# A change to a kernel

A Trainium2 kernel in raw Bass. Each change is traced through the code before it is run; then its result is given, and at the end why.

## The inputs

From the reference program:

~~~python
D_MODEL = 2048
BATCH = 1
SEQ = 256
DEPTH = 1
HEAD_DIM = 128
N_HEADS = D_MODEL // HEAD_DIM
N_HEADS_SB = N_HEADS // 2
N_HEADS_DIL = N_HEADS - N_HEADS_SB
D_SB = N_HEADS_SB * HEAD_DIM
D_DIL = N_HEADS_DIL * HEAD_DIM
QKV_WIDTH = 3 * (D_SB + D_DIL)
DILATED_BRANCHES = ((128, 1), (512, 4), (2048, 16))
QUERY_BLOCK = 128
D_FF = 5504
CONV_WIDTH = 3
ROPE_THETA = 10000.0
RMS_EPS = 1e-6
MIX_WIDTH = D_MODEL
LRU_WIDTH = MIX_WIDTH // 2
GMLP_WIDTH = MIX_WIDTH - LRU_WIDTH
IN_WIDTH = 2 * LRU_WIDTH + 2 * GMLP_WIDTH
LRU_HEADS = 8
LRU_HEAD_DIM = LRU_WIDTH // LRU_HEADS
CONV_WIDTH_2 = 4
CONV_LEFT = 2
LRU_C = 8.0
GMLP_HEADS = 8
GMLP_HEAD_DIM = GMLP_WIDTH // GMLP_HEADS
CHUNK = 128
PEER_HEADS = 8
PEER_KEYS = 128
PEER_EXPERTS = PEER_KEYS * PEER_KEYS
PEER_TOPK = 16
PEER_QDIM = 256
PEER_HALF = PEER_QDIM // 2
PEER_BLOCK = 128
EPS = 1e-6
_drawn_inputs = setup_inputs
def setup_inputs(seed=0):
    out = dict(first_inputs(seed))
    for name, value in second_inputs(seed + 1).items():
        if name != "x":
            out[name + "_2"] = value
    return out
def setup_inputs(seed=0):
    import zlib
    import numpy as np
    out = dict(_drawn_inputs(seed))
    spreads = {}
    factors = {'mix_norm_g_2': 3.428,
     'lru_b_a_2': 32.302,
     'lru_b_x_2': 8.0,
     'gmlp_ln_g_2': 35.243,
     'gmlp_ln_b_2': 38.586,
     'ffn_norm_g_2': 30.168,
     'final_norm_g_2': 8.019,
     'conv_b_2': 2.908,
     'gmlp_b_s_2': 3.747}
    for name, (base, spread) in spreads.items():
        noise = np.random.default_rng([zlib.crc32(name.encode()), seed]).standard_normal(out[name].shape)
        drawn = base * np.exp(spread * noise) if base else spread * noise
        out[name] = __import__('jax').numpy.asarray(drawn.astype(out[name].dtype))
    for name, factor in factors.items():
        out[name] = (out[name] * factor).astype(out[name].dtype)
    return out
~~~

## The kernel

This version passes the check below. Parts that the changes do not touch are left out, as marked.

~~~python
import concourse.bass as bass
from concourse import mybir
import numpy as np
F32 = mybir.dt.float32
F32R = mybir.dt.float32r
U32 = mybir.dt.uint32
F16 = mybir.dt.float16
ALU = mybir.AluOpType
ACT = mybir.ActivationFunctionType
AX = mybir.AxisListType
D = 2048
T = 256
TS = 32
TD = T - TS
# ... lines 15 to 23 left out
RANGES = [(0, 43), (43, 86), (86, 128)]
NI = 43
# ... lines 26 to 47 left out
NP = _p
# ... lines 49 to 55 left out
for _u in range(NP // 2):
# ... lines 57 to 59 left out
ROWS = 128 * TS // 128
# ... lines 61 to 63 left out
SLOT = {p - P_U[0]: k for k, p in enumerate(sorted(PLACES))}
assert len(SLOT) == 2 * NROW + 1
def half(tb):
# ... lines 67 to 72 stand in the diff
        self.h, self.l = self.hl[:, 0, :, :], self.hl[:, 1, :, :]
def build(nc, A, out):
    sems = {}
    def S(name):
        if name not in sems:
            sems[name] = nc.alloc_semaphore("s_" + name)
        return sems[name]
    def at(name, kb, shape, dt=F32):
        return nc.alloc_sbuf_tensor_at(name, shape, dt, offset=BASE + int(kb * KB))
    RA, RB, RC = 78, 110, 142
# ... lines 83 to 86 left out
    ident = at("ident", 72, [128, 128])
# ... lines 88 to 92 left out
    st = at("st", 75.5, [128, 256])
    eps, one = cst[:, 0:1], cst[:, 1:2]
    warm = at("warm", RB + 30, [128, 128])
    XA, XB = Mat(at, "XA", RA), Mat(at, "XB", RB)
    ps = nc.alloc_psum_tensor("ps", [128, 8, 512], F32)
    bank = [ps[:, i, :] for i in range(8)]
    gp = at("gp", RC, [128, D])
    tmp0 = at("tmpx", RB, [128, 2, D])
    vt = at("vt", RC, [128, 2, D])
    QK = at("QK", RC + 16, [128, 4, 2, T])
    am_sb = at("am_sb", RC + 24, [128, 384])
    am_dl = at("am_dl", RC + 25.5, [128, 384])
    mul_dl = at("mul_dl", RC + 27, [128, 384])
    cosT = at("cosT", RC + 28.5, [128, T])
# ... lines 107 to 113 stand in the diff
    fo = at("fo", RC, [128, 2, D])
    g2 = at("g2", RC + 24, [128, D])
    junk1 = at("junk", RC + 32, [128, 2, 512])
    junkx1, junkf1 = at("junkx", RC + 36, [128, 2, 512]), at("junkf", RC + 40, [128, 512])
    tmp1 = at("tmp2", RB, [128, 2, D])
    Y = Mat(at, "Y", RB, NF)
    up = [at(f"up{i}", RB + 94 + i, [128, T]) for i in range(3)]
    acc = [at(f"acc{i}", RB + 86 + i, [128, T]) for i in range(8)]
# ... lines 122 to 124 left out
    junk2 = at("junk2", RB + 86, [128, 2, 512])
    junkx2, junkf2 = at("junkx2", RB + 90, [128, 2, 512]), at("junkf2", RB + 94, [128, 512])
# ... lines 127 to 144 left out
    SG = NI * TD / 256
# ... lines 146 to 157 left out
    yT = [at("yT0", 8, [128, 8, TD]), at("yT1", o + 10.25, [128, 8, TD])]
# ... lines 159 to 176 left out
    S_BUSY = int((SG - 16) * 256 / TD)
    xd = nc.dram_tensor("x_mid", [2, 128, D], F32)
    xr = at("xr", RA, [128, 2, D])
# ... lines 180 to 185 stand in the diff
        tiles += [A[name][i] for i in range(n)]
    for a, b in RANGES:
# ... lines 188 to 198 left out
    def split_hi(e, g):
# ... lines 200 to 204 left out
        if g >= NQ:
            e.wait_ge(S("piece"), g - NQ + 2)
        e.copy(hiR[:, r:r + 2, :], raw[n % NR][:, q:q + 2, :]).then_inc(S("hi"), 1)
# ... lines 208 to 219 left out
    def wide(e, g, q, X, dst, nt):
        wait_piece(e, g)
        hi, lo = hiR[:, g % NQ, :], loR[:, g % NQ, :]
        both = dst[:, 0:2 * nt].rearrange("p (a t) -> p a t", a=2)
# ... lines 224 to 228 left out
        m.then_inc(S("piece"), 1)
    def stationary(e, g, q, X, dst):
# ... lines 231 to 238 left out
        m.then_inc(S("piece"), 1)
    def moving(e, g, xh, xl, dsts, first, last):
        wait_piece(e, g)
        hi, lo = hiR[:, g % NQ, :], loR[:, g % NQ, :]
        for tb in range(2):
# ... lines 244 to 247 left out
        m.then_inc(S("piece"), 1)
# ... lines 249 to 255 left out
    def dve_norm_scale(e, i, q):
        if q == 0:
            e.wait_ge(S(norm_load[i][0]), norm_load[i][1])
        for tb in range(2):
            if i in (1, 2):
                e.wait_ge(S("xb"), 8 * (i - 1) + 2 * q + tb + 1)
            e.scalar_tensor_tensor(norm_tmp[i][:, tb, quarter(q)], x[:, tb, quarter(q)], norm_rs[i][:, tb:tb + 1],
                                   norm_gain[i][:, quarter(q)], ALU.mult, ALU.mult).then_inc(S("ntmp"), 1)
    def pe_norm_turn(e, i, q):
        for tb in range(2):
# ... lines 266 to 274 left out
        for tb in range(2):
# ... lines 276 to 279 left out
        for tb in tbs:
# ... lines 281 to 292 left out
    def pe_norm_first(e, i, b):
        pe_keep(e, i, 0, b)
        if i == 0:
            e.wait_ge(S("ident"), 16)
# ... lines 297 to 304 left out
    def dve_root(e, n, ss):
        e.wait_ge(S("sqrt"), n + 1)
        e.reciprocal(ss[:, 4:6], ss[:, 2:4]).then_inc(S("rs"), 1)
        e.wait_ge(S("rs"), n + 1)
    def dve_sum_parts(e, n, col):
        e.reduce_sum(st[:, col + 8:col + 10], st[:, col:col + 8].rearrange("p (a b) -> p a b", a=2),
# ... lines 311 to 317 stand in the diff
    def dve_out_evac(e, i, fb, end):
        cs = quarter(fb)
        if fb == 0:
            e.wait_ge(S(out_load[i][0]), out_load[i][1])
        e.wait_ge(S("piece"), end)
        e.tensor_tensor(out_fo[i][:, 1, cs], bank[out_banks[i][fb][1]][:, :], out_gain[i][:, cs],
                        ALU.mult).then_inc(S("fo"), 1)
        e.wait_ge(S("fsq"), 8 * i + 2 * fb + 1)
        e.tensor_tensor(out_fo[i][:, 0, cs], bank[out_banks[i][fb][0]][:, :], out_gain[i][:, cs],
                        ALU.mult).then_inc(S("fo"), 1)
    def act_out_square(e, i, fb):
        for tb in range(2):
# ... lines 330 to 334 left out
            e.activation(out_junk[i][:, tb, :], bank[out_banks[i][fb][tb]][:, :], ACT.Square,
                         accum_out=st[:, c:c + 1]).then_inc(S("fsq"), 1)
# ... lines 337 to 339 left out
    def dve_cross(e, i, fb):
        cs = quarter(fb)
        if i:
            e.wait_ge(S("xb"), 8)
        for tb in (1, 0):
# ... lines 345 to 348 left out
            e.scalar_tensor_tensor(junkx[i][:, tb, :], x[:, tb, cs], 2.0, out_fo[i][:, tb, cs], ALU.mult, ALU.mult,
                                   accum_out=st[:, c:c + 1]).then_inc(S("sxf"), 1)
    def act_cross(e, i, fb):
        for tb in (1, 0):
# ... lines 353 to 357 left out
            e.activation(junkf[i][:, :], out_fo[i][:, tb, quarter(fb)], ACT.Square,
                         accum_out=st[:, c:c + 1]).then_inc(S("sff"), 1)
    def dve_x_new(e, i, q, tb):
        cs, r = quarter(q), out_col[i] + 12 + tb
        e.scalar_tensor_tensor(x[:, tb, cs], out_fo[i][:, tb, cs], st[:, r:r + 1], x[:, tb, cs], ALU.mult,
                               ALU.add).then_inc(S("xb"), 1)
    def dve_branch(e, i, end):
# ... lines 365 to 376 left out
        for tb in range(2):
            r = st[:, col + 12 + tb:col + 13 + tb]
            e.scalar_tensor_tensor(st[:, c + 20 + tb:c + 21 + tb], st[:, c + 18 + tb:c + 19 + tb], r,
                                   st[:, c + 16 + tb:c + 17 + tb], ALU.mult, ALU.add).then_inc(S("quad"), 1)
        for tb in range(2):
            r = st[:, col + 12 + tb:col + 13 + tb]
            e.wait_ge(S("quad"), 5 * i + tb + 2)
            e.scalar_tensor_tensor(st[:, col + 24 + tb:col + 25 + tb], st[:, c + 20 + tb:c + 21 + tb], r,
                                   sum_x[i][:, tb:tb + 1], ALU.mult, ALU.add).then_inc(S("quad"), 1)
# ... lines 386 to 392 left out
        for tb in range(2):
# ... lines 394 to 404 left out
    def act_branch(e, i, end):
        col = out_col[i]
        e.wait_ge(S("piece"), end)
# ... lines 408 to 420 left out
    def act_sqrt_table(e, n):
        e.activation(st[:, 250 + n:251 + n], cst[:, 1:2], ACT.Sqrt)
    CROSS_AT = [36, 42, 54]
    def values(e, dst, probs, c):
        vs = slice(c * 128, (c + 1) * 128)
        e.matmul(dst[:, 0:128], vt[:, 0, vs], probs[:, 0:128], start=True, stop=True)
        e.matmul(dst[:, 128:256], vt[:, 0, vs], probs[:, 128:256], start=True, stop=False)
        return e.matmul(dst[:, 128:256], vt[:, 1, vs], probs[:, 256:384], start=False, stop=True)
    def pe_attention(e, s):
# ... lines 430 to 448 stand in the diff
                    S("dl_sc"), 1)
            elif d == 11:
                e.wait_ge(S("dl_pr"), 2 * h + 2)
                for j in range(3):
                    m = e.transpose(bank[2][:, j * 128:(j + 1) * 128], tdl[3][:, j * 128:(j + 1) * 128], ident[:, :])
                m.then_inc(S("dl_tr"), 1)
            elif d == 14:
                e.wait_ge(S("dl_pt"), h + 1)
# ... lines 457 to 465 left out
            if d == 2:
                e.wait_ge(S("qk"), 4 * h + 4)
                if h:
                    e.wait_ge(S("sb_zs"), h)
                q, k = QK[:, r, 0, :], QK[:, r, 1, :]
# ... lines 471 to 473 left out
            elif d == 7:
                e.wait_ge(S("sb_sp"), h + 1)
# ... lines 476 to 482 stand in the diff
                e.matmul(bank[6][:, 128:256], ones[:, :], sp[:, 256:384], start=False, stop=True)
                e.matmul(bank[6][:, 256:384], tri[:, :], sp[:, 256:384], start=True, stop=True).then_inc(
# ... lines 485 to 494 left out
    def act_attention(e, s):
        j, left = divmod(s - 4, 4)
        if left == 0 and 0 <= j < 32:
            h, kind, a = j // 4, 1 - j // 2 % 2, j % 2
# ... lines 499 to 506 stand in the diff
        for h in range(8):
            d = s - (16 * h + 8)
            seg = (slice(0, 128), slice(128, 384))
            if d == 7:
# ... lines 511 to 513 left out
                for i in range(2):
                    e.activation(tdl[3][:, seg[i]], tdl[2][:, seg[i]], ACT.Exp, bias=st[:, 18 + i:19 + i]).then_inc(
                        S("dl_ex"), 1)
            elif d == 9:
                e.wait_ge(S("dl_rd"), h + 1)
                for i in range(2):
                    e.mul(tdl[3][:, seg[i]], tdl[3][:, seg[i]], st[:, 22 + i:23 + i]).then_inc(S("dl_pr"), 1)
            elif d == 12:
                e.wait_ge(S("dl_tr"), h + 1)
                e.copy(tdl[2][:, 0:384], bank[2][:, 0:384]).then_inc(S("dl_pt"), 1)
# ... lines 524 to 534 left out
            elif d == 20:
                e.wait_ge(S("dl_y"), h + 1)
                e.copy(XB.h[:, 8 + h, :], tdl[3][:, 0:T]).then_inc(S("dl_hi"), 1)
# ... lines 538 to 562 left out
            elif d == 17:
                e.wait_ge(S("sb_y"), h + 1)
                e.copy(XB.h[:, h, :], tsb[3][:, 0:T]).then_inc(S("sb_hi"), 1)
    def dve_attention(e, s):
        j, left = divmod(s - 5 if s != 128 else 124, 4)
        if left == 0 and 0 <= j < 32 and s != 129:
            to = QK[:, (2 * (j // 4) + 1 - j // 2 % 2) % 4, j % 2, :]
            e.wait_ge(S("qk_part"), j + 1)
            e.tensor_tensor(to, to, bank[j % 2][:, 0:T], ALU.add).then_inc(S("qk"), 1)
        for h in range(8):
            d = s - (16 * h + 8)
            r = (2 * h + 1) % 4
            qk = QK[:, r, :, :]
            u0 = tdl[0][:, :].rearrange("p (a t) -> p a t", a=2)
            u1 = tdl[1][:, :].rearrange("p (a t) -> p a t", a=2)
            seg = (slice(0, 128), slice(128, 384))
            mx, nm, den, rd = (st[:, 16 + 2 * i:18 + 2 * i] for i in range(4))
            if d == 1:
                e.wait_ge(S("qk"), 4 * h + 2)
# ... lines 582 to 601 stand in the diff
                for i in range(2):
                    e.reduce_max(mx[:, i:i + 1], tdl[2][:, seg[i]], AX.X).then_inc(S("dl_mx"), 1)
                e.wait_ge(S("dl_mx"), 2 * h + 2)
                e.tensor_scalar(nm, mx, -1.0, None, ALU.mult).then_inc(S("dl_nm"), 1)
# ... lines 606 to 612 stand in the diff
                e.wait_ge(S("dl_den"), 2 * h + 2)
                e.reciprocal(rd, den).then_inc(S("dl_rd"), 1)
            elif d == 19:
# ... lines 616 to 618 left out
                e.scalar_tensor_tensor(tdl[3][:, 0:T], bank[4][:, 0:T], hg[:, 8 + h:9 + h], tdl[5][:, 0:T], ALU.mult,
                                       ALU.mult).then_inc(S("dl_y"), 1)
            d = s - (16 * h + 16)
# ... lines 622 to 628 stand in the diff
                e.wait_ge(S("sb_l1"), h + 1)
                if h:
                    e.wait_ge(S("sb_lo"), h)
                e.scalar_tensor_tensor(tsb[3][:, 0:384], tsb[0][:, 0:384], 0.0, tsb[2][:, 0:384], ALU.max,
                                       ALU.add).then_inc(S("sb_sp"), 1)
# ... lines 634 to 639 left out
                e.scalar_tensor_tensor(tsb[3][:, 0:T], bank[7][:, 0:T], hg[:, h:h + 1], tsb[5][:, 0:T], ALU.mult,
                                       ALU.mult).then_inc(S("sb_y"), 1)
    def pool_attention(e, s):
# ... lines 643 to 649 stand in the diff
                e.tensor_tensor(XB.l[:, 8 + h, :], tdl[3][:, 0:T], XB.h[:, 8 + h, :].bitcast(F32),
                                ALU.subtract).then_inc(S("dl_lo"), 1)
# ... lines 652 to 657 left out
    def act_up_part(e, t):
        e.wait_ge(S("piece"), P_UP + (4 * t + 4 if t >= UPQ else 13 + t))
        if t >= 3:
            e.wait_ge(S("conv"), 2 * (t - 2))
        e.copy(up[t % 3][:, :], bank[t % 8][:, T:2 * T]).then_inc(S("up_part"), 1)
    def dve_up_sum(e, t):
        e.wait_ge(S("up_part"), t + 1)
        e.tensor_tensor(up[t % 3][:, :], up[t % 3][:, :], bank[t % 8][:, 0:T], ALU.add).then_inc(S("up_sum"), 1)
# ... lines 666 to 669 left out
    def dve_conv(e, t, ch, dst):
        e.wait_ge(S("tap"), t + 1)
        e.scalar_tensor_tensor(dst[:, 1:T], up[t % 3][:, 0:T - 1], cw[:, 1, ch:ch + 1], dst[:, 1:T], ALU.mult,
                               ALU.add).then_inc(S("conv"), 1)
        e.wait_ge(S("conv"), 2 * t + 1)
        e.scalar_tensor_tensor(dst[:, 2:T], up[t % 3][:, 0:T - 2], cw[:, 0, ch:ch + 1], dst[:, 2:T], ALU.mult,
                               ALU.add).then_inc(S("conv"), 1)
    def act_ffn(e, s):
# ... lines 678 to 694 left out
        elif d == 5:
            e.wait_ge(S("gated"), c + 1)
            e.copy(Y.h[:, c, :], acc[2 * r][:, :]).then_inc(S("y_hi"), 1)
# ... lines 698 to 750 left out
    def act_mixer(e, s):
        j, d = divmod(s - 4, 4)
        if d == 0 and 0 <= j < 24:
            p, v = divmod(j, 6)
            e.wait_ge(S("piece"), P_IN + 4 * j + 4)
            if v >= 4:
                e.activation(guT[:, 2 * p + v - 4, :], bank[j % 3][:, 0:T], ACT.Gelu_apprx_tanh).then_inc(S("inev"), 1)
            elif v % 2:
                e.copy(grT[:, 2 * p + v // 2, :], bank[j % 3][:, 0:T]).then_inc(S("inev"), 1)
            else:
                if j == 0:
                    e.wait_ge(S("xpz"), 16)
                e.copy(xp[2 * p + v // 2][:, 2:258], bank[j % 3][:, 0:T]).then_inc(S("inev"), 1)
# ... lines 764 to 772 left out
        for p in range(4):
# ... lines 774 to 799 left out
            elif d == 31:
                for i in range(2):
# ... lines 802 to 804 left out
                    for v in range(2):
                        e.activation(lQ[i][:, v, :], lR[i][:, v, :], ACT.Exp,
                                     scale=st[:, 200 + 8 * v + c:201 + 8 * v + c]).then_inc(S("aexp"), 1)
# ... lines 808 to 812 left out
            elif d in (39, 41):
                c = 2 * p + (d - 39) // 2
                e.wait_ge(S("hprod"), c + 1)
                e.copy(XA.h[:, c, :], lQ[c % 2][:, 0, :]).then_inc(S("l_hi"), 1)
        p, d = divmod(s - 25, 24)
        if d in (0, 4) and 0 <= p < 4:
            c = 2 * p + d // 4
            e.wait_ge(S("gm_mul"), c + 1)
            e.copy(XA.h[:, 8 + c, :], gm[c % 2][:, :]).then_inc(S("gm_hi"), 1)
    def dve_mixer(e, s):
        for p in range(4):
            d = s - 24 * p
            if d in (17, 18, 19):
                j = d - 16
                for i in range(2):
# ... lines 828 to 832 left out
                    e.scalar_tensor_tensor(lX[i][:, :], xp[c][:, j:j + T], lv[:, 8 * j + c:8 * j + c + 1],
                                           lX[i][:, :], ALU.mult, ALU.add).then_inc(S("xc"), 1)
# ... lines 835 to 898 left out
        for tb in range(2):
# ... lines 900 to 921 left out
        for tb in range(2):
# ... lines 923 to 932 left out
        for tb in range(2):
# ... lines 934 to 979 left out
        for n, tb in enumerate((1, 0)):
# ... lines 981 to 989 left out
    def dve_choice(e, s):
# ... lines 991 to 1037 left out
        for n, tb in enumerate((1, 0)):
# ... lines 1039 to 1045 left out
            if d == 0:
# ... lines 1047 to 1056 left out
                e.scalar_tensor_tensor(pb[:, :], pa[:, :], -16.0, pb[:, :], ALU.mult, ALU.add).then_inc(S("dec"), 1)
            elif d in (1, 4):
# ... lines 1059 to 1063 left out
                e.tensor_tensor(eq[:, :, :], place[:, :].unsqueeze(2).to_broadcast([128, 128, 16]),
                                io16[:, None, :].to_broadcast([128, 128, 16]), ALU.is_equal).then_inc(S("dec"), 1)
            elif d in (2, 5):
# ... lines 1067 to 1069 left out
                e.tensor_tensor(ev, ev, v2(xf)[:, :, None, :].to_broadcast([128, 8, 16, 16]), ALU.mult).then_inc(S("dec"), 1)
# ... lines 1071 to 1073 left out
            elif d == 7:
                e.tensor_tensor(v2(e1), bv, bv[:, :, 0:1].to_broadcast([128, 8, 16]), ALU.subtract).then_inc(S("dec"), 1)
            elif d == 9:
# ... lines 1077 to 1081 left out
                e.tensor_tensor(v2(g_), v2(e1), rc.unsqueeze(2).to_broadcast([128, 8, 16]), ALU.mult).then_inc(S("dec"), 1)
            elif d == 10 and n == 0:
                own, ids = slice(TD - 128, 128), xi
                e.wait_ge(S("dec"), 16)
                e.scalar_tensor_tensor(ids[own, :], I_[own, :], 128.0, J_[own, :], ALU.mult, ALU.add).then_inc(
# ... lines 1087 to 1090 left out
                for j in range(128 // TS):
                    part, cs = slice(TS * j, TS * j + TS), slice(ROWS * j, ROWS * j + ROWS)
                    e.tensor_copy(idx[part, :, 0], ids[own, cs]).then_inc(S("sp_ix"), 1)
                    e.tensor_scalar(idx[part, :, 1], ids[own, cs], 1.0, None, ALU.add).then_inc(S("sp_ix"), 1)
                    e.tensor_copy(gs[part, :], g_[own, cs]).then_inc(S("sp_ix"), 1)
# ... lines 1096 to 1104 left out
    def dve_gates(e, r, s):
        i0, i1 = RANGES[r]
        ni = i1 - i0
        for n in gate_at(r, s):
# ... lines 1109 to 1115 left out
            e.tensor_tensor(OJ[v][:, :, :], selb[:, 1, ts].unsqueeze(2).to_broadcast([128, 4, 128]),
                            ioh[:, None, :].to_broadcast([128, 4, 128]), ALU.is_equal).then_inc(S("g_og"), 1)
            e.tensor_tensor(OI[v][:, :, 0:ni], selb[:, 0, ts].unsqueeze(2).to_broadcast([128, 4, ni]),
                            ioh[:, None, i0:i1].to_broadcast([128, 4, ni]), ALU.is_equal).then_inc(S("g_oi"), 1)
            e.wait_ge(S("g_oi"), k + 1)
            e.tensor_tensor(OG[v][:, :, :, 0:ni], OI[v][:, None, :, 0:ni].to_broadcast([128, 2, 4, ni]),
                            selb[:, 2:4, ts].unsqueeze(3).to_broadcast([128, 2, 4, ni]), ALU.mult).then_inc(
# ... lines 1123 to 1142 left out
    def act_u_part(e, r, s):
# ... lines 1144 to 1147 left out
        e.wait_ge(S("piece"), P_U[r] + 4 * i + 4)
# ... lines 1149 to 1152 left out
        e.copy(S_[:, i, :], bank[u_bank(r) + i % 2][:, TD:2 * TD]).then_inc(S("u_part"), 1)
    def dve_u_sum(e, r, s):
# ... lines 1155 to 1159 left out
        e.tensor_tensor(S_[:, i, :], S_[:, i, :], bank[u_bank(r) + i % 2][:, 0:TD], ALU.add).then_inc(S("u_sum"), 1)
# ... lines 1161 to 1181 left out
    def act_act(e, r, p):
# ... lines 1183 to 1187 left out
        e.copy(ah[:, i, :], G_[:, i, :]).then_inc(S("a_hi"), 1)
# ... lines 1189 to 1197 left out
    def v_bank(r, f):
        return (u_bank(r) + 4 * (1 - f % 2)) % 8
    def experts_out(e, r, f, i):
        i0, i1 = RANGES[r]
# ... lines 1202 to 1204 left out
        for j in range(4):
            wh, wl = hi[:, j * 128:(j + 1) * 128], lo[:, j * 128:(j + 1) * 128]
            b = bank[v_bank(r, f) + j]
# ... lines 1208 to 1213 stand in the diff
        if d != 1 or not 1 <= f <= 4:
            return
        f -= 1
        e.wait_ge(S("piece"), P_VV[r] + (RANGES[r][1] - RANGES[r][0]) * (f + 1))
        to = yT[f // 2][:, 4 * (f % 2):4 * (f % 2) + 4, :]
        b = v_bank(r, f)
        if r:
            e.wait_ge(S("v_sum"), 8 * (r - 1) + 2 * f + 2)
            e.tensor_tensor(to, to, ps[:, b:b + 4, 0:TD], ALU.add).then_inc(S("v_sum"), 1)
        else:
            e.tensor_copy(to, ps[:, b:b + 4, 0:TD]).then_inc(S("v_sum"), 1)
        e.wait_ge(S("v_sum"), 8 * r + 2 * f + 1)
        e.tensor_tensor(to, to, ps[:, b:b + 4, TD:2 * TD], ALU.add).then_inc(S("v_sum"), 1)
# ... lines 1227 to 1247 left out
    def dve_rows(e, s):
# ... lines 1249 to 1253 left out
        if m is not None:
            e.wait_ge(S(f"row{m % 2}"), 16 * (m // 2 + 1))
            rg, cs = ring[m % 2][:, :], slice(1024 * (m % 2), 1024 * (m % 2) + 1024)
# ... lines 1257 to 1262 left out
            elif j == 0:
                e.wait_ge(S("sp_a"), 1)
                e.tensor_scalar(vsum[:, cs], rg, gated[:, 0:1], None, ALU.mult).then_inc(S("sp_use"), 1)
            else:
                e.wait_ge(S("sp_use"), m - 1)
                e.scalar_tensor_tensor(vsum[:, cs], rg, gated[:, j:j + 1], vsum[:, cs], ALU.mult, ALU.add).then_inc(
                    S("sp_use"), 1)
        if SLOT.get(s) == NROW:
            e.wait_ge(S("sp_use"), NROW)
            e.tensor_tensor(gated[:, :], dots[:, :, 0], dots[:, :, 1], ALU.add).then_inc(S("sp_dot"), 1)
    Y_AT = [NI - 1 + 26 + (NI - 1) * f for f in range(3)]
# ... lines 1274 to 1283 stand in the diff
                m = e.transpose(bank[y_bank(f, tb)][0:n, j * 128:(j + 1) * 128],
                                yT[f // 2][:, 4 * (f % 2) + j, 128 * tb:128 * tb + n], ident[:, :])
            m.then_inc(S("y_tr"), 1)
    def pe_rows_sum(e):
        e.wait_ge(S("sp_use"), 2 * NROW)
        e.wait_ge(S("end_const"), 48)
        e.wait_ge(S("v_sum"), 16 + 6)
        for f in range(4):
            m = e.matmul(bank[v_bank(2, 2) + f][:, :], sel4[:, :], vsum[:, quarter(f)], start=True, stop=True)
        m.then_inc(S("sp_sum"), 1)
    def dve_rows_sum(e):
        e.wait_ge(S("sp_sum"), 1)
        own = slice(TD - 128, 128)
        e.wait_ge(S("end_const"), 48)
        for f in range(4):
            e.tensor_tensor(xr[own, 1, quarter(f)], xr[own, 1, quarter(f)], bank[v_bank(2, 2) + f][own, :],
                            ALU.add).then_inc(S("sp_x"), 1)
    def dve_y_sum(e, f):
        cs = quarter(f)
        for tb, n in ((0, 128), (1, TD - 128)):
            e.wait_ge(S("y_tr"), 2 * f + tb + 1)
            if f == 0:
                e.wait_ge(S("end_const"), 48)
            e.tensor_tensor(xr[0:n, tb, cs], xr[0:n, tb, cs], bank[y_bank(f, tb)][0:n, :], ALU.add).then_inc(
                S("xacc"), 1)
    def act_x_square(e, f):
        for tb in range(2):
            e.wait_ge(S("xacc"), 2 * f + tb + 1)
            if tb:
                e.wait_ge(S("sp_x"), 4)
            if f:
                e.wait_ge(S("xfsq"), 2 * f + tb - 1)
            e.activation(junk4[:, tb, :], xr[:, tb, quarter(f)], ACT.Square,
                         accum_out=st[:, 120 + 4 * tb + f:121 + 4 * tb + f]).then_inc(S("xfsq"), 1)
    def pe_program(e):
        e.wait_ge(S("cst"), 3)
        pe_norm_first(e, 0, 0)
        for fb in range(4):
            pair = (2 * (fb % 2), 2 * (fb % 2) + 1)
            if fb >= 2:
                e.wait_ge(S("vt"), 2 * (fb - 1))
# ... lines 1325 to 1331 left out
        for j in range(32):
            e.wait_ge(S("vt"), 6)
            if j >= 2:
                e.wait_ge(S("qk"), j - 1)
# ... lines 1336 to 1338 left out
        for n, (fb, k) in enumerate(WO_ORDER):
            pair = out_banks[0][fb]
            if n == 0:
                e.wait_ge(S("qk"), 32)
            if (fb, k) == (1, 0):
                e.wait_ge(S("dl_pt"), 8)
# ... lines 1345 to 1369 left out
        for fb in range(4):
# ... lines 1371 to 1380 left out
        for fb in range(2):
# ... lines 1382 to 1396 left out
        for n, (fb, k) in enumerate(WO2_ORDER):
# ... lines 1398 to 1424 left out
        for r, (i0, i1) in enumerate(RANGES):
            n = i1 - i0
            for i in range(n):
                if r and i == 0:
                    e.wait_ge(S("v_sum"), 8 * r - 2)
# ... lines 1430 to 1438 left out
            for f in range(4):
                if f == 0:
                    e.wait_ge(S("v_sum"), 8 * r)
# ... lines 1442 to 1444 left out
                else:
                    e.wait_ge(S("v_sum"), 8 * r + 2 * f - 2)
                    if r == 2:
                        e.wait_ge(S("xacc"), 2 * f - 2)
                for i in range(n):
# ... lines 1450 to 1452 left out
                    for y in range(3):
                        if r == 2 and n * f + i == Y_AT[y]:
# ... lines 1455 to 1461 stand in the diff
        act_sqrt_table(e, 0)
        e.wait_ge(S("x0"), 16)
# ... lines 1464 to 1490 left out
        for n in range(64):
# ... lines 1492 to 1496 left out
            for fb, end in ((0, 30), (1, 31), (2, 47)):
                if n == end + 1:
# ... lines 1499 to 1501 left out
                    e.wait_ge(S("piece"), P_WO + end + 1)
# ... lines 1503 to 1514 left out
        for n in range(4 * NF):
            split_hi(e, P_DN + n + LA)
            act_ffn(e, 8 * NF + n)
            if n % NF == 0 and n:
                e.wait_ge(S("piece"), P_DN + n)
# ... lines 1520 to 1554 left out
        for r, (i0, i1) in enumerate(RANGES):
# ... lines 1556 to 1565 left out
            for s in range(n):
# ... lines 1567 to 1569 left out
                    act_gelu(e, r, n + s)
                act_act(e, r, s)
                act_rows(e, P_VV[r] - P_U[0] + s)
# ... lines 1573 to 1581 stand in the diff
        for tb in range(2):
            e.copy(vt[:, tb, quarter(fb)], bank[pair[tb]][:, :]).then_inc(S("vt"), 1)
    def act_gv(e, fb):
        e.wait_ge(S("piece"), P_GV + 16 * fb + 16)
        for tb in range(2):
            e.activation(gv[:, tb, quarter(fb)], bank[2 * fb + tb][:, :], ACT.Gelu_apprx_tanh).then_inc(S("gv"), 1)
    def act_x2_square(e, fb):
        for tb in range(2):
# ... lines 1590 to 1592 left out
            e.activation(junk3[:, tb, :], x[:, tb, quarter(fb)], ACT.Square,
                         accum_out=st[:, 88 + 4 * tb + fb:89 + 4 * tb + fb]).then_inc(S("x2sq"), 1)
    def dve_program(e):
# ... lines 1596 to 1688 left out
        for r, (i0, i1) in enumerate(RANGES):
# ... lines 1690 to 1701 left out
            for s in range(n):
# ... lines 1703 to 1707 left out
                if s < n:
                    dve_v_sum(e, r, s)
                dve_rows(e, P_VV[r] - P_U[0] + s)
                if r == 2 and s == ROWS_AT + 3:
                    dve_rows_sum(e)
# ... lines 1713 to 1728 stand in the diff
            e.tensor_tensor(x[:, tb, quarter(fb)], x[:, tb, quarter(fb)], bank[2 * (fb % 2) + tb][:, :],
                            ALU.add).then_inc(S("x2"), 1)
    def dve_lambda(e, i):
        e_, z_, z2, pl, sp_ = (lz[:, 16 * j:16 * j + 16] for j in range(5))
        lam, c2, c4 = lv[:, 72:88], lz[:, 80:96], st[:, 200:216]
# ... lines 1734 to 1738 left out
        if n == 0:
            e.tensor_scalar(z2, e_, 2.0, None, ALU.add).then_inc(S("lam"), 1)
# ... lines 1741 to 1746 left out
        elif n == 4:
            e.tensor_scalar(pl, z2, 1.0 / 17, 1.0 / 15, ALU.mult, ALU.add).then_inc(S("lam"), 1)
        elif 5 <= n < 19:
            if n % 2:
                e.tensor_tensor(pl, pl, z2, ALU.mult).then_inc(S("lam"), 1)
            else:
                e.tensor_scalar(pl, pl, 1.0 / (13 - (n - 6)), None, ALU.add).then_inc(S("lam"), 1)
# ... lines 1754 to 1757 left out
        elif n == 21:
            e.scalar_tensor_tensor(sp_, pl, 2.0, sp_, ALU.mult, ALU.add).then_inc(S("lam"), 1)
# ... lines 1760 to 1779 left out
    def load(e, name, dst, src):
        e.dma_start(dst, src).then_inc(S(name), 16)
    def sp_program(e):
# ... lines 1783 to 1785 left out
        load(e, "ident", ident[:, :], A["ident"])
# ... lines 1787 to 1789 left out
        load(e, "start_const", hg[:, :], A["head_gain"])
        load(e, "start_const", cw[:, :, :], A["convw"])
# ... lines 1792 to 1798 stand in the diff
            elif n == P_WO // 4 + 7:
                e.wait_ge(S("sb_lo"), 8)
                e.wait_ge(S("dl_lo"), 8)
                load(e, "g2", g2[:, :], A["g_pre_ffn"].partition_broadcast(128))
            elif n == P_DN // 4 + 4:
                e.wait_ge(S("piece"), P_DN)
                load(e, "ffn_const", g3[:, :], A["g_post_ffn"].partition_broadcast(128))
                load(e, "ffn_const", g4[:, :], A["g_mix2"].partition_broadcast(128))
            elif n == P_GV // 4 + 4:
                e.wait_ge(S("piece"), P_GV)
# ... lines 1809 to 1822 left out
            elif n == P_Q // 4 + 4:
                e.wait_ge(S("ntmp"), 32)
                load(e, "x_out", xd.ap().rearrange("t p d -> p t d"), x[:, :, :])
                for j in range(128 // TS):
                    load(e, "hrep", hrep[TS * j:TS * j + TS, :], tmp3[TD - 128:128, 1, :])
            elif n == P_VV[2] // 4 + 4:
                e.wait_ge(S("piece"), P_VV[2])
                load(e, "end_const", gf[:, :], A["g_final"].partition_broadcast(128))
                load(e, "end_const", sel4[:, :], A["sel4"])
                load(e, "end_const", xr[:, :, :], xd.ap().rearrange("t p d -> p t d"))
            for p in range(3):
                if n == P_IN // 4 + 6 * p + 10:
# ... lines 1835 to 1843 stand in the diff
    pe_program(nc.tensor)
    act_program(nc.scalar)
    dve_program(nc.vector)
    pool_program(nc.gpsimd)
def _constants():
    f = np.float32
    i = np.arange(128)
# ... lines 1851 to 1858 stand in the diff
        same = (qq - kk) % dil == 0
        dist = (qq - kk) // dil
        count += same & (qq >= kk) & (dist <= window // dil)
    m = np.concatenate([count[0:128, 0:128], count[128:256, :]], 1)
    c["mul_dl"] = m
    c["sel4"] = (TD - 128 + k % TS == q).astype(f)
    c["am_dl"] = np.where(m > 0, 0.0, NEG)
    inv = (np.float32(10000.0) ** (-np.arange(0, 128, 2, dtype=f) / f(128))).astype(f)
# ... lines 1867 to 1873 stand in the diff
def _stat(W):
    K, F = W.shape
    return np.ascontiguousarray(W.reshape(K // 128, 128, F // 128, 128).transpose(2, 1, 0, 3)).reshape(
        F // 128, 128, -1)
def _mov(W, pieces=None):
# ... lines 1879 to 1882 left out
    a = np.stack([a[k, :, fb] for fb, k in pieces]).reshape(-1, 4, 128, 512).transpose(0, 2, 1, 3)
    return np.ascontiguousarray(a).reshape(-1, 128, 2048)
# ... lines 1885 to 1890 left out
    I = {n: np.asarray(a) for n, a in inputs.items()}
# ... lines 1892 to 1947 left out
~~~

## The check

Each version is built for the chip and then run in the instruction-level simulator with its race detector on. The run must end, and the outputs must be finite and agree with the reference within bounds. A version can fail by a data race, a semaphore race, a deadlock, NaN or inf, wrong values, a read of memory that it has not written, or a refusal by the build. The simulator fills memory that was never written with NaN and refuses most reads of bytes that still belong to an earlier tile.

## Change 1, to the kernel above

~~~diff
--- before.py
+++ after.py
@@ -67,6 +67,7 @@
     return slice(tb * 128, (tb + 1) * 128)
 def quarter(fb):
     return slice(fb * 512, (fb + 1) * 512)
+ATT = 16 * 8
 class Mat:
     def __init__(self, at, name, kb, n=KC):
         self.hl = at(name, kb, [128, 2, n, T], F32R)
@@ -107,7 +108,6 @@
     sinT = at("sinT", RC + 29.5, [128, T])
     tri = at("tri", RC + 30.5, [128, 128])
     ones = at("ones", RC + 31, [128, 128])
-    perm = at("perm", RC + 31.5, [128, 128])
     tdl = [at(f"tdl{j}", RC + 32 + 2 * j, [128, 512]) for j in range(6)]
     tsb = [at(f"tsb{j}", RC + 44 + 2 * j, [128, 512]) for j in range(6)]
     g1 = at("g1", RC + 56, [128, D])
@@ -180,6 +180,7 @@
     gf = at("gf", RA + 16, [128, D])
     junk4 = at("junk4", RA + 24, [128, 3, 512])
     sel4 = at("sel4", RA + 30, [128, 128])
+    yE = at("yE", RB + 2 * SG, [128, 4, TD])
     tiles = []
     for name, n in (("w_in_v", 16), ("w_in_qk", 32), ("w_out", 16), ("w_up", 86), ("w_down", 43), ("w_gv", 8),
                     ("w_in2", 24), ("w_out2", 16), ("w_q", 16)):
@@ -311,7 +312,7 @@
                      AX.X).then_inc(S("part"), 1)
     out_fo = [fo, fo2]
     out_gain = [g1, g3]
-    out_load = [("att_const", 16 * 9), ("ffn_const", 32)]
+    out_load = [("att_const", ATT), ("ffn_const", 32)]
     out_junk = [junk1, junk2]
     out_col = [8, 40]
     out_banks = [[(0, 1), (2, 3), (0, 1), (2, 3)], [(6, 7), (0, 1), (2, 3), (4, 5)]]
@@ -430,19 +431,13 @@
         for h in range(8):
             d = s - (16 * h + 8)
             r = (2 * h + 1) % 4
-            if d == 1:
-                e.wait_ge(S("qk"), 4 * h + 2)
-                if h:
-                    e.wait_ge(S("dl_pt"), h)
-                else:
-                    e.wait_ge(S("att_const"), 16 * 9)
-                    e.wait_ge(S("vt"), 8)
-                e.matmul(bank[2][:, :], perm[:, :], QK[:, r, :, :].rearrange("p a t -> p (a t)"), start=True,
-                         stop=True).then_inc(S("dl_perm"), 1)
-            elif d == 5:
+            if d == 5:
                 e.wait_ge(S("dl_add"), h + 1)
                 if h:
                     e.wait_ge(S("dl_ln"), 2 * h)
+                else:
+                    e.wait_ge(S("att_const"), ATT)
+                    e.wait_ge(S("vt"), 8)
                 q, k = tdl[0][:, 0:T], tdl[0][:, T:2 * T]
                 e.matmul(bank[3][:, 0:128], q[:, 0:128], k[:, 0:128], start=True, stop=True)
                 e.matmul(bank[3][:, 128:384], q[:, 128:256], k[:, 0:256], start=True, stop=True).then_inc(
@@ -476,7 +471,7 @@
                 if h:
                     e.wait_ge(S("sb_ln"), 2 * h)
                 else:
-                    e.wait_ge(S("att_const"), 16 * 9)
+                    e.wait_ge(S("att_const"), ATT)
                 sp = tsb[3]
                 e.matmul(bank[6][:, 0:128], tri[:, :], sp[:, 0:128], start=True, stop=True)
                 e.matmul(bank[6][:, 128:256], tri[:, :], sp[:, 128:256], start=True, stop=False)
@@ -499,8 +494,8 @@
             e.wait_ge(S("piece"), P_QK + 4 * j + 4)
             if h >= 2:
                 if kind:
-                    e.wait_ge(S("dl_perm"), h - 1)
                     e.wait_ge(S("dl_u0"), h - 1)
+                    e.wait_ge(S("dl_u1"), 2 * (h - 1))
                 else:
                     e.wait_ge(S("sb_z"), h - 1)
             e.copy(QK[:, (2 * h + kind) % 4, a, :], bank[j % 2][:, T:2 * T]).then_inc(S("qk_part"), 1)
@@ -582,20 +577,20 @@
                 if h:
                     e.wait_ge(S("dl_sc"), h)
                 else:
-                    e.wait_ge(S("att_const"), 16 * 9)
+                    e.wait_ge(S("att_const"), ATT)
                 e.tensor_tensor(u0, qk, cosT[:, None, :].to_broadcast([128, 2, T]), ALU.mult).then_inc(S("dl_u0"), 1)
             elif d == 2:
-                e.wait_ge(S("dl_perm"), h + 1)
                 if h == 0:
-                    e.wait_ge(S("att_const"), 16 * 9)
-                e.tensor_tensor(u1, bank[2][:, :].rearrange("p (a t) -> p a t", a=2),
-                                sinT[:, None, :].to_broadcast([128, 2, T]), ALU.mult).then_inc(S("dl_u1"), 1)
+                    e.wait_ge(S("att_const"), ATT)
+                for to, of in ((slice(0, 64), slice(64, 128)), (slice(64, 128), slice(0, 64))):
+                    e.tensor_tensor(u1[to, :, :], QK[of, r, :, :], sinT[of, None, :].to_broadcast([64, 2, T]),
+                                    ALU.mult).then_inc(S("dl_u1"), 1)
             elif d == 6:
                 e.wait_ge(S("dl_sc"), h + 1)
                 if h:
                     e.wait_ge(S("dl_val"), h)
                 else:
-                    e.wait_ge(S("att_const"), 16 * 9)
+                    e.wait_ge(S("att_const"), ATT)
                 e.scalar_tensor_tensor(tdl[2][:, 0:384], bank[3][:, 0:384], SCALE, am_dl[:, :], ALU.mult,
                                        ALU.add).then_inc(S("dl_sm"), 1)
                 e.wait_ge(S("dl_sm"), h + 1)
@@ -606,7 +601,7 @@
             elif d == 8:
                 e.wait_ge(S("dl_ex"), 2 * h + 2)
                 if h == 0:
-                    e.wait_ge(S("att_const"), 16 * 9)
+                    e.wait_ge(S("att_const"), ATT)
                 for i in range(2):
                     e.scalar_tensor_tensor(tdl[3][:, seg[i]], tdl[3][:, seg[i]], 1.0, mul_dl[:, seg[i]], ALU.mult,
                                            ALU.mult, accum_out=den[:, i:i + 1]).then_inc(S("dl_den"), 1)
@@ -622,7 +617,7 @@
             if d == 3:
                 e.wait_ge(S("sb_z"), h + 1)
                 if h == 0:
-                    e.wait_ge(S("att_const"), 16 * 9)
+                    e.wait_ge(S("att_const"), ATT)
                 e.scalar_tensor_tensor(tsb[0][:, 0:384], bank[5][:, 0:384], SCALE, am_sb[:, :], ALU.mult,
                                        ALU.add).then_inc(S("sb_zs"), 1)
             elif d == 5:
@@ -643,7 +638,7 @@
         for h in range(8):
             d = s - (16 * h + 8)
             if d == 2:
-                e.wait_ge(S("dl_u1"), h + 1)
+                e.wait_ge(S("dl_u1"), 2 * h + 2)
                 e.tensor_tensor(tdl[0][:, :], tdl[0][:, :], tdl[1][:, :], ALU.add).then_inc(S("dl_add"), 1)
             elif d == 20:
                 e.wait_ge(S("dl_hi"), h + 1)
@@ -1208,6 +1203,8 @@
             e.matmul(b[:, 0:2 * TD].rearrange("p (a t) -> p a t", a=2), wh, hl[:, :, i, :], start=(i == 0), stop=False,
                      skip_group_check=True)
             m = e.matmul(b[:, 0:TD], wl, hl[:, 0, i, :], start=False, stop=(i == i1 - i0 - 1), skip_group_check=True)
+            if g == NP - 1 and j < 3:
+                m.then_inc(S("v_end"), 1)
         m.then_inc(S("piece"), 1)
     def dve_v_sum(e, r, s):
         f, d = divmod(s, RANGES[r][1] - RANGES[r][0])
@@ -1274,10 +1271,42 @@
     ROWS_AT = Y_AT[2] - 8
     SQUARE_AT = [ROWS_AT + 6, ROWS_AT + 9, ROWS_AT + 17]
     def y_bank(f, tb):
-        return v_bank(2, f) + tb
+        return v_bank(2, f) + tb if f < 3 else v_bank(2, 2) + 2 + tb
+    def wait_end(e, j):
+        if j < 3:
+            e.wait_ge(S("v_end"), j + 1)
+        else:
+            e.wait_ge(S("piece"), NP)
+    def act_end_part(e):
+        for j in range(4):
+            wait_end(e, j)
+            e.copy(yE[:, j, :], bank[v_bank(2, 3) + j][:, TD:2 * TD]).then_inc(S("y_act"), 1)
+    def dve_end_part(e):
+        e.wait_ge(S("v_sum"), 16)
+        for j in range(4):
+            e.wait_ge(S("y_act"), j + 1)
+            e.tensor_tensor(yT[1][:, 4 + j, :], yT[1][:, 4 + j, :], bank[v_bank(2, 3) + j][:, 0:TD],
+                            ALU.add).then_inc(S("v_sum"), 1)
+    def pe_end_turn(e):
+        e.wait_ge(S("sp_x"), 4)
+        for j in range(4):
+            e.wait_ge(S("v_sum"), 16 + 6 + j + 1)
+            for tb, n in ((0, 128), (1, TD - 128)):
+                to = bank[y_bank(3, tb)][0:n, j * 128:(j + 1) * 128]
+                cs = slice(128 * tb, 128 * tb + n)
+                e.matmul(to, yT[1][:, 4 + j, cs], ident[:, :], start=True, stop=False)
+                m = e.matmul(to, yE[:, j, cs], ident[:, :], start=False, stop=True)
+                if j == 3:
+                    m.then_inc(S("y_tr"), 1)
+    def dve_gain(e, f):
+        cs = quarter(f)
+        e.wait_ge(S("end_const"), 48)
+        e.wait_ge(S("xfsq"), 2 * f + 2)
+        e.tensor_tensor(xr[:, :, cs], xr[:, :, cs], gf[:, None, cs].to_broadcast([128, 2, 512]),
+                        ALU.mult).then_inc(S("y_out"), 1)
     def pe_y_turn(e, f):
         e.wait_ge(S("v_sum"), 16 + 2 * f + 2)
-        if f >= 2:
+        if f == 2:
             e.wait_ge(S("sp_x"), 4)
         for tb, n in ((0, 128), (1, TD - 128)):
             for j in range(4):
@@ -1455,7 +1484,7 @@
                             pe_y_turn(e, y)
                     if r == 2 and n * f + i == ROWS_AT:
                         pe_rows_sum(e)
-        pe_y_turn(e, 3)
+        pe_end_turn(e)
     def act_program(e):
         ss = st[:, 0:6]
         e.wait_ge(S("cst"), 2)
@@ -1573,9 +1602,16 @@
                 for f in range(3):
                     if r == 2 and s == SQUARE_AT[f]:
                         act_x_square(e, f)
+                if r == 2 and s == SQUARE_AT[2] + 1:
+                    act_sqrt_table(e, 3)
+        act_end_part(e)
         act_x_square(e, 3)
         e.wait_ge(S("part"), 4)
         act_root(e, 6, st[:, 128:134])
+        e.wait_ge(S("rs"), 7)
+        e.wait_ge(S("y_out"), 3)
+        for tb, cs in ((1, slice(0, 1024)), (1, quarter(2)), (0, quarter(2))):
+            e.mul(xr[:, tb, cs], xr[:, tb, cs], st[:, 132 + tb:133 + tb]).then_inc(S("y_act"), 1)
     def act_values(e, fb):
         pair = (2 * (fb % 2), 2 * (fb % 2) + 1)
         e.wait_ge(S("piece"), P_V + 16 * fb + 16)
@@ -1713,16 +1749,19 @@
                 for f in range(3):
                     if r == 2 and s == Y_AT[f] + 4:
                         dve_y_sum(e, f)
-        dve_v_sum(e, 2, 4 * (RANGES[2][1] - RANGES[2][0]) + 1)
+                    if r == 2 and s == SQUARE_AT[f] + 5:
+                        dve_gain(e, f)
+        dve_end_part(e)
         dve_y_sum(e, 3)
         e.wait_ge(S("xfsq"), 8)
         dve_sum_parts(e, 6, 120)
         dve_root(e, 6, st[:, 128:134])
         e.wait_ge(S("end_const"), 48)
-        for tb in range(2):
-            for fb in range(4):
-                e.scalar_tensor_tensor(xr[:, tb, quarter(fb)], xr[:, tb, quarter(fb)], st[:, 132 + tb:133 + tb],
-                                       gf[:, quarter(fb)], ALU.mult, ALU.mult).then_inc(S("y_out"), 1)
+        e.wait_ge(S("y_out"), 3)
+        e.tensor_scalar(xr[:, 0, 0:1024], xr[:, 0, 0:1024], st[:, 132:133], None, ALU.mult).then_inc(S("y_out"), 1)
+        for tb in (1, 0):
+            e.scalar_tensor_tensor(xr[:, tb, quarter(3)], xr[:, tb, quarter(3)], st[:, 132 + tb:133 + tb],
+                                   gf[:, quarter(3)], ALU.mult, ALU.mult).then_inc(S("y_out"), 1)
     def dve_x2(e, fb):
         e.wait_ge(S("piece"), P_WO2 + WO2_END[fb])
         for tb in range(2):
@@ -1792,7 +1831,7 @@
         for n in range(NR, NT):
             fetch(e, n)
             if n == NR:
-                for dst, name in ((cosT, "cosT"), (sinT, "sinT"), (perm, "perm"), (am_dl, "am_dl"),
+                for dst, name in ((cosT, "cosT"), (sinT, "sinT"), (am_dl, "am_dl"),
                                   (mul_dl, "mul_dl"), (am_sb, "am_sb"), (tri, "tri"), (ones, "ones")):
                     load(e, "att_const", dst[:, :], A[name])
                 load(e, "att_const", g1[:, :], A["g_post_mix"].partition_broadcast(128))
@@ -1835,9 +1874,11 @@
                     for i in range(2):
                         e.wait_ge(S("gates"), 2 * p + i + 1)
                         load(e, f"lw{i}", lw[i][:, :, :], A["lw"][2 * p + 2 + i])
-        for n in range(4):
-            tb, cs = n // 2, slice(1024 * (n % 2), 1024 * (n % 2) + 1024)
-            e.wait_ge(S("y_out"), 2 * n + 2)
+        for tb, half_row, by_dve, by_act in ((0, 0, 4, 0), (1, 0, 4, 5), (1, 1, 5, 6), (0, 1, 6, 7)):
+            cs = slice(1024 * half_row, 1024 * half_row + 1024)
+            e.wait_ge(S("y_out"), by_dve)
+            if by_act:
+                e.wait_ge(S("y_act"), by_act)
             e.dma_start(out[tb][:, cs], xr[:, tb, cs]).then_inc(S("out"), 16)
         e.wait_ge(S("out"), 64)
     sp_program(nc.sync)
@@ -1851,8 +1892,7 @@
     k, q = i[:, None], i[None, :]
     strict = np.where(k < q, 0.0, NEG)
     c = {"ident": np.eye(128), "tri": (k >= q).astype(f), "ones": np.ones((128, 128)),
-         "am_sb": np.concatenate([strict, np.zeros((128, 128)), strict], 1),
-         "perm": (k == (q + 64) % 128).astype(f), "iota": i}
+         "am_sb": np.concatenate([strict, np.zeros((128, 128)), strict], 1), "iota": i}
     count = np.zeros((T, T))
     qq, kk = np.arange(T)[:, None], np.arange(T)[None, :]
     for window, dil in ((128, 1), (512, 4), (2048, 16)):
@@ -1867,7 +1907,7 @@
     ang = (np.arange(T, dtype=f)[:, None] * inv[None, :]).astype(f)
     cos, sin = np.cos(ang).T, np.sin(ang).T
     c["cosT"] = np.concatenate([cos, cos], 0)
-    c["sinT"] = np.concatenate([-sin, sin], 0)
+    c["sinT"] = np.concatenate([sin, -sin], 0)
     c = {n: np.ascontiguousarray(a, dtype=f) for n, a in c.items()}
     c["iota_h"] = np.arange(128, dtype=np.float16)
     return c
~~~

### Trace

1. The hunks in order:
- `ATT = 16 * 8` replaces `16 * 9` in every `att_const` wait.
- The `perm` tile goes, with its load, its constant and the PE permutation matmul into bank 2 (`dl_perm`).
- `yE` is added at `RB + 2 * SG`, shape [128, 4, 224].
- PE at d == 5, h == 0 now takes the `att_const` and `vt` waits.
- ACT's QK overwrite waits on `dl_u0` and `dl_u1` at 2(h-1).
- DVE d == 2 becomes two 64-partition products that swap halves. Pool waits `dl_u1` at 2h+2, and `sinT` changes sign order.
- The last piece adds `v_end`.
- `y_bank(3, tb)` moves to `v_bank(2, 2) + 2 + tb`.
- `act_end_part`, `dve_end_part`, `pe_end_turn` and `dve_gain` are new.
- ACT preloads Sqrt, and final scaling is split between ACT and DVE on `y_act` and `y_out`. The output DMAs are reordered.

2. Count of `att_const`. The loop loads cosT, sinT, am_dl, mul_dl, am_sb, tri and ones, which is 7, and `g1` makes 8. 8 × 16 = 128 = `ATT`, also used by `out_load`. The old count was 9 with perm, so it agrees.

3. Rotation arithmetic. The old matmul gave row q the value of row (q+64)%128, times [-sin, sin]. New: `u1[0:64] = QK[64:128] * sinT[64:128]`, and `sinT` rows 64..127 are now -sin. Rows 64..127 get QK[0:64] times +sin. These are the same values. Each instruction has both SBUF inputs in one quadrant (64 and 64, or 0 and 0). Only the output starts elsewhere, which under the Trainium skill's page "VectorE: DVE Perf Modes" at most makes the instruction held; its hang condition concerns the two inputs. Shapes are [64, 2, 256] throughout.

4. Does d == 2 read QK before it is summed? DVE d == 1, one step earlier on the same queue, waits `qk` at 4h+2, the completed sums of j = 4h and 4h+1. That is slot (2h+1)%4, the one read.

5. Overwrite of QK. For h = 2, kind 1, the slot is 5%4 = 1, last used by head 0. The waits are `dl_u0` 1 and `dl_u1` 2, both of head 0's products. For h = 7 they are 6 and 12, head 5's last. The permutation matmul was the other reader and is gone.

6. Overwrite of tdl[1]. Pool's add of head h-1 reads it. PE's scores wait `dl_add` h and raise `dl_sc` to h, and DVE d == 1 waits `dl_sc` h before d == 2. Pool's own wait, 2h+2, covers both halves: 2 at h = 0, 16 at h = 7.

7. Removed PE waits. These were `qk` 4h+2, `dl_pt` h, `att_const` and `vt` 8. Bank 2 is now first written by the transpose at d == 11 (s = 19). `vt` 8 is waited at s = 13 before bank 3 is written, so ACT has drained both. For later heads, could the transpose hit bank 2 while ACT copies head h-1? PE at d == 14 of head h-1 (s = 16h+6) waits `dl_pt` h, before s = 16h+19. That wait orders it.

8. `v_end`. In piece NP-1, `m` for j = 0, 1, 2 increments `v_end`, and j = 3 increments `piece`. `wait_end` asks 1, 2, 3 and then `piece` NP. `m` is each bank's last matmul, and TensorE matmuls complete in order, so both column halves are final. ACT reads bank j, then DVE waits `y_act` j+1 and reads the same bank. PE is by then in later banks, so no two engines share one. The line defining `g` is left out.

9. `v_sum` arithmetic. Before the tail it is 16 + 6 = 22. `dve_end_part` raises it to 23..26, and PE waits 16+6+j+1 = 23..26. `to` equals old yT plus columns 0:TD. The remainder TD:2TD is in `yE` and is added by the second matmul. PE's wait on `v_sum` implies `y_act` j+1, so `yE[:, j]` is written first. The old sum is complete.

10. Banks of `pe_end_turn`. `v_bank(2,2)+2` and `+3` last held `pe_rows_sum` output. DVE read it in `dve_rows_sum`, and PE waits `sp_x` 4. `y_bank(2, tb)` is +0 and +1, hence disjoint. Does a later `start=True` spoil an earlier group? The Trainium skill's page "PSUM — Partial Sum Buffer" says it clears bits, not data, over the bank and written quadrants. The order is start, accumulate, then the other bank; no group is open when the next start in that bank comes. Output shapes are [128,128] and [96,128], fp32 operands in SBUF, with `ident` as the moving side. `y_tr` goes 6, 7, 8, and `dve_y_sum(3)` waits 7 and 8.

11. Loop timing. `Y_AT` = 68, 110, 152; `ROWS_AT` = 144; `SQUARE_AT` = 150, 153, 161. DVE gains fall at 155, 158, 166. Gain 0 waits `xfsq` 2: ACT at 150 needs `xacc` 2 (DVE 72) and `sp_x` 4 (DVE 147). Gain 2 waits `xfsq` 6: ACT at 161 needs `xacc` 6 (DVE 156). None points to a later DVE step. Range 2 has 4 × 42 = 168 pieces, so 166 should be inside the loop; its header prints `range(n)` with the value of n left out.

12. Gain ordering. `xfsq` 2f+2 implies `xacc` 2f+2 and `sp_x` 4, so DVE's own earlier writes are complete. The squares were taken before the gain multiplies, so the mean square is unaffected. `gf` is covered by `end_const` 48, three loads.

13. Tail cycle check. ACT copies need PE pieces only. DVE adds need `y_act`. PE turns need `v_sum`. DVE sums need `y_tr`. ACT square 3 needs `xacc` 7 and 8. DVE needs `xfsq` 8, and `act_root` needs `part` 4. Then `rs` 7. The chain is linear.

14. Final writes. `y_out`: 3 gains, then 4 (tb 0, 0:1024), 5 (tb 1, q3), 6 (tb 0, q3). `y_act`: 4 copies, then 5 (tb 1, 0:1024), 6 (tb 1, q2), 7 (tb 0, q2). DMA waits (4,0), (4,5), (5,6), (6,7) match each half row exactly. Quarters 0..2 receive gain then scale. Quarter 3 gets both in one instruction. ACT waits `y_out` 3 and `rs` 7 before its multiplications, and DVE's regions are disjoint from them. Each semaphore has one incrementing engine. `act_sqrt_table(e, 3)` writes st column 253, inside 256; Square is a filler function by the Trainium skill's page "ScalarE: Activation LUTs" only in a loose sense (it lists "cheap functions"), but loads are placed by the compiler anyway.

15. Space of `yE`. SG = 43 × 224 / 256 = 37.625, so it spans 185.25 to 188.75 KB, below the 206 KB end of `g1`. A two-part activation buffer from `RB` would end exactly there. Lines placing its neighbours are left out. It is written only after the last piece's matmuls, and the printed tail also uses xr, gf, junk4, st, ident, yT. yT1 is at `o + 10.25`, and `o` is not printed.

16. Weighing: no printed line gives a fault. The riskiest new accesses are ACT's and DVE's reads of `v_bank(2, 3) + j` while the last piece still runs. They are closed by the per-bank `v_end` and then `y_act` j+1. The remaining doubt is `yE`'s unseen neighbours. The forecast is that the version passes.

Verdict before the run: it passes the check (chance of passing: 80 in 100).

### Result

The version passed the check. It also gave the right result on a Trainium2 chip.

## Why change 1 passed

A near version failed with a data race:

~~~text
PsumBankConflict: PSUM bank conflict (core 0): Activation READ(ps) and the earlier DVE READ(ps) both use PSUM bank 0, partitions 0-31, and nothing orders them: the earlier instruction is DVE instruction #3044 and engine Activation is only synchronized with DVE instructions through #3042.
Prior Instruction I-34204 : DVE TensorTensor wait:S[s_v_end]>=1 out=[dt.float32@yT1_161_set+896:[[1792, 128], [1, 224]]] in=[dt.float32@yT1_161_set+896:[[1792, 128], [1, 224]], dt.float32@ps_set:[[4096, 128], [1, 224]]] op=AluOpType.add  update:S[s_v_sum]++1
[cut]
~~~

From that version to this one:

~~~diff
--- before.py
+++ after.py
@@ -1285,5 +1285,5 @@
         e.wait_ge(S("v_sum"), 16)
         for j in range(4):
-            wait_end(e, j)
+            e.wait_ge(S("y_act"), j + 1)
             e.tensor_tensor(yT[1][:, 4 + j, :], yT[1][:, 4 + j, :], bank[v_bank(2, 3) + j][:, 0:TD],
                             ALU.add).then_inc(S("v_sum"), 1)
@@ -1291,5 +1291,4 @@
         e.wait_ge(S("sp_x"), 4)
         for j in range(4):
-            e.wait_ge(S("y_act"), j + 1)
             e.wait_ge(S("v_sum"), 16 + 6 + j + 1)
             for tb, n in ((0, 128), (1, TD - 128)):
~~~

The riskiest place is the tail, where ACT and DVE both read `bank[v_bank(2, 3) + j]`: ACT copies columns `TD:2 * TD` in `act_end_part`, and DVE adds columns `0:TD` in `dve_end_part`. The columns are disjoint but the bank is the same. The PSUM skill page counts a read against a read in one bank and quadrant as a collision, whatever the columns.

This version orders the pair with `e.wait_ge(S("y_act"), j + 1)` before each DVE add. ACT raises `y_act` with the copy itself, so DVE enters bank j only after that read has completed. ACT may then be reading bank j+1, which is another bank.

The near version had `wait_end(e, j)` on DVE instead. Both engines then waited only for PE's matmuls: `v_end` for j below 3, and `piece` at NP for j = 3. The message names this pair: the DVE add with `wait:S[s_v_end]>=1` and an Activation read of `ps`, both in bank 0, partitions 0-31. Activation was synchronized with DVE only through #3042, and the add was #3044.

The wait also covers `yE`. The near version had `y_act` on PE in `pe_end_turn`. Here PE waits for `v_sum` at 16+6+j+1, which DVE raises only after `y_act` j+1, so `yE[:, j, cs]` is already written.

The trace in hindsight. The forecast was right. Step 8 decided it, with steps 9 and 16: `v_end` or `piece` makes each bank final, and `y_act` j+1 puts DVE's read after ACT's.

Step 15 is false in "written only after the last piece's matmuls". ACT writes `yE[:, 0, :]` after `v_end` 1, when only the first of the last piece's four banks is finished; only j = 3 waits for `piece` at NP.

Step 15 also guessed at a buffer ending where `yE` starts. Steps 8 and 11 lacked the lines for `g` and `n`. Step 14 left the Square table loosely argued. The passing run found no conflict over `yE`, whose neighbours are not printed. The right chip result came from a run of this version; the near version on a chip is not run.

To carry over. When the evacuation of one PSUM bank and quadrant is split between ACT and DVE, check that one engine's read is ordered after the other's, for example by a semaphore raised by that read: waiting only for the same matmul leaves them unordered, and disjoint columns do not help.
